# A change to a kernel

A Trainium2 kernel in raw Bass. Each change is traced through the code before it is run; then its result is given, and at the end why.

## The inputs

From the reference program:

~~~python
D_MODEL = 1024
BATCH = 1
SEQ = 512
DEPTH = 2
CHUNK = 64
N_A = DEPTH // 2
N_B = DEPTH - N_A
N_MEM = 256
MEM_HEADS = 4
MEM_HEAD_DIM = D_MODEL // 16
MEM_W = MEM_HEADS * MEM_HEAD_DIM
GM_W = D_MODEL - MEM_W
GM_GROUPS = 6
GM_GC = GM_W // GM_GROUPS
GM_CHUNK = 128
SB_W = D_MODEL - MEM_W
SB_HEAD_DIM = 64
SB_HEADS = SB_W // SB_HEAD_DIM
SB_BLOCK = 128
D_FF = 2816
EPS = 1e-6
kernel_name = "yoco_gmlp_stickbreaking_macaron_memory"
_drawn_inputs = setup_inputs
def setup_inputs(seed: int = 0) -> dict:
    key = jax.random.key(seed)
    ks = iter(jax.random.split(key, 32))
    f32 = jnp.float32
    def w(shape, fan_in):
        return jax.random.normal(next(ks), shape, f32) * (fan_in ** -0.5)
    def gain(shape):
        return 1.0 + 0.02 * jax.random.normal(next(ks), shape, f32)
    return {
        "x": jax.random.normal(next(ks), (BATCH, SEQ, D_MODEL), f32),
        "mem": jax.random.normal(next(ks), (BATCH, N_MEM, D_MODEL), f32),
        "ffn1_norm": gain((DEPTH, D_MODEL)),
        "ffn1_w_gate": w((DEPTH, D_MODEL, D_FF), D_MODEL),
        "ffn1_w_up": w((DEPTH, D_MODEL, D_FF), D_MODEL),
        "ffn1_w_down": w((DEPTH, D_FF, D_MODEL), D_FF),
        "mix_norm": gain((DEPTH, D_MODEL)),
        "ffn2_norm": gain((DEPTH, D_MODEL)),
        "ffn2_w_gate": w((DEPTH, D_MODEL, D_FF), D_MODEL),
        "ffn2_w_up": w((DEPTH, D_MODEL, D_FF), D_MODEL),
        "ffn2_w_down": w((DEPTH, D_FF, D_MODEL), D_FF),
        "mem_norm": gain((D_MODEL,)),
        "w_mem_kv": w((DEPTH, D_MODEL, 2 * MEM_W), D_MODEL),
        "a_w_in": w((N_A, D_MODEL, 2 * GM_W + MEM_W), D_MODEL),
        "a_v_norm": gain((N_A, GM_W)),
        "a_w_spatial": w((N_A, GM_GROUPS, GM_CHUNK, GM_CHUNK), GM_CHUNK),
        "a_b_spatial": gain((N_A, GM_GROUPS, GM_CHUNK)),
        "a_w_out": w((N_A, GM_W + MEM_W, D_MODEL), GM_W + MEM_W),
        "kv_norm": gain((D_MODEL,)),
        "w_kv": w((D_MODEL, 2 * SB_W), D_MODEL),
        "b_w_in": w((N_B, D_MODEL, SB_W + MEM_W), D_MODEL),
        "b_w_out": w((N_B, SB_W + MEM_W, D_MODEL), SB_W + MEM_W),
        "final_norm": gain((D_MODEL,)),
    }
def setup_inputs(seed=0):
    import zlib
    import numpy as np
    out = dict(_drawn_inputs(seed))
    spreads = {}
    factors = {'ffn1_norm': 4.786,
     'mix_norm': 3.402,
     'ffn2_norm': 6.236,
     'mem_norm': 8.0,
     'a_v_norm': 6.907,
     'a_b_spatial': 6.236,
     'kv_norm': 31.04,
     'final_norm': 7.94}
    for name, (base, spread) in spreads.items():
        noise = np.random.default_rng([zlib.crc32(name.encode()), seed]).standard_normal(out[name].shape)
        drawn = base * np.exp(spread * noise) if base else spread * noise
        out[name] = __import__('jax').numpy.asarray(drawn.astype(out[name].dtype))
    for name, factor in factors.items():
        out[name] = (out[name] * factor).astype(out[name].dtype)
    return out
~~~

## The kernel

This version passes the check below. Parts that the changes do not touch are left out, as marked.

~~~python
from contextlib import ExitStack
import concourse.bass as bass
from concourse import mybir
F32 = mybir.dt.float32
F32R = mybir.dt.float32r
I32 = mybir.dt.int32
ACT = mybir.ActivationFunctionType
ALU = mybir.AluOpType
AXX = mybir.AxisListType.X
P = 128
D = 1024
T = 512
NM = 256
FF = 2816
DK = D // P
TT = T // P
MT = NM // P
MW = 256
MH, HD = 4, 64
HALF = T // 2
GW = D - MW
GK = GW // P
SH = GW // HD
CH = 64
EPS = 1e-6
SCALE = HD ** -0.5
UC = 256
# ... lines 28 to 30 left out
class Plan:
    def __init__(self):
        self.size = []
        def take(k, size=UNIT):
            first = len(self.size)
# ... lines 36 to 50 left out
        self.b_in = take(4)
        self.b_out = take(4)
        self.ffn[1].append(ffn())
        self.total = len(self.size)
PLAN = Plan()
G_MEM, G_FFN1, G_MIX, G_FFN2 = 8, (0, 40), (16, 48), (24, 56)
# ... lines 57 to 68 stand in the diff
        at = [16512]
        def region(kib):
            start = at[0]
            at[0] += int(kib * 1024)
            assert at[0] <= 229344
            return start
        def place(name, shape, offset, dt=F32):
            return nc.alloc_sbuf_tensor_at(name, shape, dt, offset=offset)
        def sem(name):
            return ctx.enter_context(nc.semaphore(name))
        r_x, r_u, r_mid_hi, r_mid_lo = region(16), region(32), region(24), region(24)
        r_raw, r_whi, r_wlo = region(16), region(16), region(16)
        r_tok_a = region(24)
        r_tok_b = r_tok_a + 12288
        r_mem = region(8)
        r_tmp = region(12)
# ... lines 85 to 102 left out
        y_hi = place("y_hi", [P, DK, T], r_mid_hi, F32R)
        y_lo = place("y_lo", [P, DK, T], r_mid_lo, F32R)
# ... lines 105 to 109 left out
        qm_a = place("qm_a", [P, 2, T], r_mid_lo + 16384 + 3072)
        kT = place("kT", [P, GK, T], r_tok_a)
        vB = place("vB", [P, TT, GW], r_tok_b)
        q_first = place("q_first", [P, 4, T], r_mid_hi + 16384)
        q_rest = place("q_rest", [P, 2, T], r_mid_lo + 16384)
        qm_b = place("qm_b", [P, 2, T], r_mid_lo + 16384 + 4096)
# ... lines 116 to 131 stand in the diff
        rms = place("rms", [P, T], r_rms)
# ... lines 133 to 139 stand in the diff
        rms_col = place("rms_col", [P, TT], small + 64)
        st_v = place("st_v", [P, 2, TT], small + 96)
        r_v = place("r_v", [P, TT], small + 160)
# ... lines 143 to 150 stand in the diff
        s_clear, s_const = sem("s_clear"), sem("s_const")
        s_gains_T, s_gains = sem("s_gains_T"), sem("s_gains")
        s_msq, s_mrms, s_mrinv = sem("s_msq"), sem("s_mrms"), sem("s_mrinv")
        s_mnorm, s_mT = sem("s_mnorm"), sem("s_mT")
        s_m_hi, s_m_lo = sem("s_m_hi"), sem("s_m_lo")
        s_xT, s_x0 = sem("s_xT"), sem("s_x0")
        s_raw = [sem("s_raw0"), sem("s_raw1")]
        s_whi, s_wlo = sem("s_whi"), sem("s_wlo")
        s_unit, s_evac = sem("s_unit"), sem("s_evac")
        s_uhi, s_ulo = sem("s_uhi"), sem("s_ulo")
        s_sq, s_acc = sem("s_sq"), sem("s_acc")
        s_ss, s_rms, s_rinv = sem("s_ss"), sem("s_rms"), sem("s_rinv")
        s_ssc, s_rmsc, s_rcol = sem("s_ssc"), sem("s_rmsc"), sem("s_rcol")
        s_silu, s_prod, s_mhi, s_mlo = sem("s_silu"), sem("s_prod"), sem("s_mhi"), sem("s_mlo")
        s_in_ws, s_wsp, s_wsT = sem("s_in_ws"), sem("s_wsp"), sem("s_wsT")
        s_gelu, s_vsq, s_vrms, s_rv, s_vn = sem("s_gelu"), sem("s_vsq"), sem("s_vrms"), sem("s_rv"), sem("s_vn")
        s_mix, s_mixed, s_yg = sem("s_mix"), sem("s_mixed"), sem("s_yg")
        s_gyhi, s_gylo = sem("s_gyhi"), sem("s_gylo")
# ... lines 169 to 176 stand in the diff
        U_MIX, U_KV = (1, 5), 3
        N_FFN = ((0, 2), (3, 5))
        N_MIX, N_FINAL = (1, 4), 6
        N_KV = 3
        ACC = DK + 1
        def mid_base(l, i, part):
            return (2 * l + i) * sum(PARTS) + (PARTS[0] if part else 0)
# ... lines 184 to 196 left out
        def _(sp):
# ... lines 198 to 201 left out
            def load_columns(n, w):
                for j in range(w.shape[1] // UC):
                    load(n + j, 0, rows(w)[:, :, j * UC:(j + 1) * UC], DK)
# ... lines 205 to 244 left out
            sp.dma_start(mem_in[:], a["mem"][0].rearrange("(m p) n -> p m n", p=P)).then_inc(s_in_mem, 16)
# ... lines 246 to 249 left out
            load_columns(PLAN.a_in + 1, a_v[:, 0:UC])
            sp.wait_ge(s_unit, PLAN.mem)
            sp.dma_start(ws_in[:], a["a_w_spatial"][0].rearrange("g t s -> t g s")).then_inc(s_in_ws, 16)
            sp.dma_start(bs[:], a["a_b_spatial"][0].partition_broadcast(P)).then_inc(s_in_ws, 16)
            load_columns(PLAN.a_in + 2, a_v[:, UC:])
            load_columns(PLAN.a_in + 4, a_u)
            load_columns(PLAN.a_out, a["a_w_out"][0])
            load_ffn(0, "ffn2", PLAN.ffn[0][1])
            load_columns(PLAN.kv, a["w_kv"])
# ... lines 259 to 267 stand in the diff
                sp.wait_ge(s_out_a, t + 1)
                sp.dma_start(out[0, t * P:(t + 1) * P, :], y_out[:, t, :]).then_inc(s_out, 16)
            sp.wait_ge(s_out, 16 * TT)
        @block.gpsimd
# ... lines 272 to 286 stand in the diff
                    part = slice(half * (m // 2), (half + 1) * (m // 2))
                    pool.wait_ge(s_whi, i * 2 + (2 * n + half + 1))
                    nc.gpsimd.tensor_tensor(w_lo[:, n % 2, part], raw[:, n % 2, part],
                                            w_hi[:, n % 2, part].bitcast(F32), ALU.subtract).then_inc(s_wlo, 1)
            def lo_until(n, end):
                while n < end:
                    k = 0
                    while n + k < end and PLAN.size[n + k] == PLAN.size[n]:
                        k += 1
                    if k > 1:
                        with pool.Fori(0, k // 2) as j:
                            i = j * 2
                            lo(n, i)
                            lo(n + 1, i)
# ... lines 301 to 311 stand in the diff
        NO_STEPS = (nothing,) * 4
        @block.tensor
        def _(pe):
            def weights(n, i):
                pe.wait_ge(s_wlo, i * 2 + (2 * n + 1))
                if n >= 2:
                    pe.wait_ge(s_evac, i + (n - 1))
            def second_half(n, i):
                pe.wait_ge(s_wlo, i * 2 + (2 * n + 2))
# ... lines 321 to 324 left out
            def unit_T(n, i, o_hi, o_lo, width=T, order=range(DK), ready=None, steps=NO_STEPS):
                weights(n, i)
                wh, wl = whi_v(n, DK), wlo_v(n, DK)
                for j, k in enumerate(order):
# ... lines 329 to 334 left out
                    for c in range(2):
                        cols = slice(c * P, (c + 1) * P)
# ... lines 337 to 340 left out
            def unit_N(n, o_hi, o_lo, tiles=TT, steps=NO_STEPS):
                weights(n, 0)
                wh, wl = whi_v(n, DK), wlo_v(n, DK)
                for t in range(tiles):
                    b, col = bank(n) + t // 2, t % 2 * UC
# ... lines 346 to 440 left out
            def mem_scores(l, h):
                q, done, pair, half = (qm_a, qm_b)[l], MH * l + h, h // 2, h % 2
# ... lines 443 to 446 left out
                for t in range(2):
                    toks = slice((2 * half + t) * P, (2 * half + t + 1) * P)
                    for e in range(2):
                        rows_ = slice(e * HD, (e + 1) * HD)
# ... lines 451 to 453 left out
            def mem_transposes(l, h):
                done = MH * l + h
                pe.wait_ge(s_pm, done + 1)
                if done:
                    pe.wait_ge(s_pylo, done)
                for m in range(MT):
                    for t in range(TT):
                        last = nc.tensor.transpose(ps[:, 6 + m, t * P:(t + 1) * P],
                                                   pm[:, t, m * P:(m + 1) * P], ident[:])
                last.then_inc(s_pt, 1)
            def mem_values(l, h):
                pe.wait_ge(s_pmT, MH * l + h + 1)
                for m in range(MT):
                    for e in range(2):
                        head = h // 2 * 2 + e
                        last = nc.tensor.matmul(ps[e * HD:(e + 1) * HD, 6, 0:HALF],
# ... lines 470 to 487 stand in the diff
                for g in range(GK):
                    last = nc.tensor.transpose(ps[:, 4 + g // 4, g % 4 * P:(g % 4 + 1) * P], ws_in[:, g, :], ident[:])
                last.then_inc(s_wsp, 1)
            def mix(g):
                if g == 0:
                    pe.wait_ge(s_vn, 1)
                    pe.wait_ge(s_wsT, 2)
                    pe.wait_ge(s_pylo, MH)
# ... lines 496 to 506 left out
            unit_T(n + 4, 0, u_hi, u_lo, steps=(lambda: mem_values(0, 3), spatial_weights, nothing, nothing))
            unit_T(n + 5, 0, u_hi, u_lo, steps=(lambda: mix(0), lambda: mix(1), nothing, nothing))
            unit_T(n + 6, 0, u_hi, u_lo, steps=(lambda: mix(2), lambda: mix(3), lambda: mix(4), lambda: mix(5)))
            def y_ready_a(k):
                if k == 6:
                    pe.wait_ge(s_pylo, MH)
                if k < GK:
# ... lines 514 to 521 stand in the diff
            out_proj(PLAN.a_out, y_ready_a)
            ffn(0, 1, PLAN.ffn[0][1])
            n = PLAN.kv
            unit_T(n, 0, u_hi, u_lo, ready=u_ready(U_KV), steps=(nothing, nothing, nothing, lambda: sum_squares(N_KV, True)))
# ... lines 526 to 528 left out
                unit_N(n + 3 + c, u_hi, u_lo)
            ffn(1, 0, PLAN.ffn[1][0])
            n = PLAN.b_in
            unit_T(n, 0, u_hi, u_lo, ready=u_ready(U_MIX[1]), steps=(nothing, nothing, nothing, lambda: sum_squares(N_MIX[1])))
# ... lines 533 to 593 stand in the diff
                if n < 2 * TT - 1:
                    if t == 0:
                        pe.wait_ge(s_xg, TT * (j + 1))
                    if n == TT:
                        pe.wait_ge(s_evac, PLAN.total)
# ... lines 599 to 610 left out
        def _(act):
            def hi_half(n, i, half):
# ... lines 613 to 619 left out
                part = slice(half * (m // 2), (half + 1) * (m // 2))
                nc.scalar.activation(w_hi[:, n % 2, part], raw[:, n % 2, part], ACT.Copy).then_inc(s_whi, 1)
            def hi(n, i=0):
                if n < PLAN.total:
                    hi_half(n, i, 0)
                    hi_half(n, i, 1)
# ... lines 626 to 628 left out
            def root_columns(done, bank=6):
                act.wait_ge(s_ssc, done + 1)
                nc.scalar.activation(rms_col[:], ps[:, bank, 0:TT], ACT.Sqrt, scale=1.0 / D,
                                     bias=eps[:]).then_inc(s_rmsc, 1)
            def chunk_out(k, i, q, gain, norm):
# ... lines 634 to 636 left out
                if norm == N_FINAL:
                    nc.scalar.activation(xg[:, bass.ds(i + k, 1), :], xT[:, bass.ds(i + k, 1), :], ACT.Copy,
                                         scale=act_gain).then_inc(s_xg, 1)
                else:
                    nc.scalar.activation(u_hi[:, bass.ds(i + k, 1), :], xT[:, bass.ds(i + k, 1), :], ACT.Copy,
                                         scale=act_gain).then_inc(s_uhi, 1)
# ... lines 643 to 682 left out
            for k in range(DK):
                act.wait_ge(s_x0, k + 1)
                nc.scalar.activation(u_hi[:, k, :], xT[:, k, :], ACT.Copy,
                                     scale=gains[:, G_FFN1[0] + k:G_FFN1[0] + k + 1]).then_inc(s_uhi, 1)
# ... lines 687 to 695 left out
            def mem_roots():
# ... lines 697 to 704 left out
                nc.scalar.activation(st_v[:, 1, 0:MT], st_v[:, 0, 0:MT], ACT.Sqrt, scale=1.0 / D,
                                     bias=eps[:]).then_inc(s_mrms, 1)
            def mem_high():
                for b in range(DK // 2):
                    act.wait_ge(s_mT, b + 1)
                    for c in range(2):
                        k = 2 * b + c
                        nc.scalar.activation(m_hi[:, k, :], ps[:, 4 + b, c * NM:(c + 1) * NM], ACT.Copy,
                                             scale=gains[:, G_MEM + k:G_MEM + k + 1]).then_inc(s_m_hi, 1)
# ... lines 714 to 719 left out
            def mem_exp(l, h):
# ... lines 721 to 728 left out
                last.then_inc(s_exp, 1)
            def mem_weights_out(l, h):
                act.wait_ge(s_pt, MH * l + h + 1)
                nc.scalar.activation(pmT[:], ps[:, 6:8, :], ACT.Copy).then_inc(s_pmT, 1)
            def mem_y(l, h):
                act.wait_ge(s_pv, MH * l + h + 1)
                toks = slice(h % 2 * HALF, (h % 2 + 1) * HALF)
                nc.scalar.activation(y_hi[:, GK + h // 2, toks], ps[:, 6, 0:HALF], ACT.Copy).then_inc(s_pyhi, 1)
            def mem_heads(l, work):
                mem_exp(l, 0)
                work(0)
                mem_weights_out(l, 0)
                mem_exp(l, 1)
                mem_y(l, 0)
                mem_weights_out(l, 1)
                mem_exp(l, 2)
                work(1)
# ... lines 746 to 758 stand in the diff
            mem_heads(0, values)
            act.wait_ge(s_gelu, 3)
            for t in range(TT):
# ... lines 762 to 766 left out
            nc.scalar.activation(st_v[:, 1, :], st_v[:, 0, :], ACT.Sqrt, scale=1.0 / GW,
                                 bias=eps[:]).then_inc(s_vrms, 1)
            for c in range(3):
                hi(n + 6 + c)
                act.wait_ge(s_evac, n + 4 + c + 1)
# ... lines 772 to 778 left out
            def out_proj(n, gain, norm):
                for c in range(4):
                    hi(n + 2 + c)
                    act.wait_ge(s_evac, n + c + 1)
                    for q in range(2):
                        chunk_out(2 * c + q, 0, q, gain, norm)
# ... lines 785 to 790 left out
            for c in range(1, 5):
                hi(n + 2 + c)
            act.wait_ge(s_unit, n + 6)
            for k in range(DK):
                nc.scalar.activation(u_hi[:, k, :], xT[:, k, :], ACT.Copy,
                                     scale=gains[:, G_FFN1[1] + k:G_FFN1[1] + k + 1]).then_inc(s_uhi, 1)
                if k == 2:
                    hi(n + 7)
            ffn(1, 0, PLAN.ffn[1][0], G_MIX[1], N_MIX[1], None)
# ... lines 800 to 830 stand in the diff
            act.wait_ge(s_rcol, 3)
            for t in range(TT):
                act.wait_ge(s_ft, TT + t + 1)
                nc.scalar.activation(y_out[:, t, T:], ps[:, OUT_BANK[TT + t], :], ACT.Copy,
                                     scale=rcol[:, t:t + 1]).then_inc(s_out_a, 1)
        @block.vector
        def _(dve):
            def tt(dst, x, y, op):
                return nc.vector.tensor_tensor(dst, x, y, op)
            def chunk_in(k, i, q, gain, event, norm):
                if norm != N_FINAL:
                    dve.wait_ge(s_uhi, i + (DK * event + k + 1))
                    nc.vector.scalar_tensor_tensor(
                        u_lo[:, bass.ds(i + k, 1), :], xT[:, bass.ds(i + k, 1), :],
                        gains[:, bass.ds(i + (gain + k), 1)],
                        u_hi[:, bass.ds(i + k, 1), :].bitcast(F32), ALU.mult, ALU.subtract).then_inc(s_ulo, 1)
# ... lines 847 to 858 left out
            def pair(n):
                return ps[:, bank(n):bank(n) + 2, :]
            def by_tokens(n):
                return pair(n).rearrange("p b (h n) -> p (b h) n", h=2)
            def scaled(dst, n):
                dve.wait_ge(s_unit, n + 1)
                tt(dst, pair(n), rinv[:].unsqueeze(1).to_broadcast([P, 2, T]), ALU.mult).then_inc(s_evac, 1)
# ... lines 866 to 868 left out
            def ffn(l, i_ffn, parts, next_gain, next_event, next_norm, norm, first_group=None, before_down=None):
                for part, (f, (gu, dn)) in enumerate(zip(PARTS, parts)):
# ... lines 871 to 891 left out
                    first = 0
# ... lines 893 to 962 left out
            def mem_weights(l, h):
# ... lines 964 to 967 left out
                tt(pm[:], pm[:], tot[:, 1, :].unsqueeze(2).to_broadcast([P, TT, NM]), ALU.mult).then_inc(s_pm, 1)
            def mem_y(l, h):
                dve.wait_ge(s_pyhi, MH * l + h + 1)
                toks = slice(h % 2 * HALF, (h % 2 + 1) * HALF)
                tt(y_lo[:, GK + h // 2, toks], ps[:, 6, 0:HALF],
                   y_hi[:, GK + h // 2, toks].bitcast(F32), ALU.subtract).then_inc(s_pylo, 1)
            def mem_heads(l, work):
                mem_max(l, 0)
                work(0)
                mem_weights(l, 0)
                mem_max(l, 1)
                mem_weights(l, 1)
                mem_y(l, 0)
                mem_max(l, 2)
                work(1)
# ... lines 983 to 994 stand in the diff
            mem_heads(0, values)
            mem_y(0, MH - 1)
            dve.wait_ge(s_wsp, 1)
# ... lines 998 to 1004 left out
            tt(val[:], val[:], r_v[:].unsqueeze(2).to_broadcast([P, TT, GW]), ALU.mult).then_inc(s_vn, 1)
            dve.wait_ge(s_in_ws, 32)
            def gmlp_low(g):
                dve.wait_ge(s_gyhi, g + 1)
                tt(y_lo[:, g, :], t_up[:, g % 2, :], y_hi[:, g, :].bitcast(F32), ALU.subtract).then_inc(s_gylo, 1)
# ... lines 1010 to 1029 left out
            def out_proj(n, gain, event, norm):
                for c in range(4):
                    dve.wait_ge(s_unit, n + c + 1)
                    x_k = xT[:, 2 * c:2 * c + 2, :]
                    tt(x_k, pair(n + c), x_k, ALU.add).then_inc(s_evac, 1)
                    for q in range(2):
                        chunk_in(2 * c + q, 0, q, gain, event, norm)
# ... lines 1037 to 1045 left out
            for k in range(DK):
                dve.wait_ge(s_uhi, DK * U_FFN[1][0] + k + 1)
                nc.vector.scalar_tensor_tensor(u_lo[:, k, :], xT[:, k, :],
                                               gains[:, G_FFN1[1] + k:G_FFN1[1] + k + 1],
                                               u_hi[:, k, :].bitcast(F32), ALU.mult, ALU.subtract).then_inc(s_ulo, 1)
            scaled_columns(vB[:, :, 2 * UC:], n + 5)
            ffn(1, 0, PLAN.ffn[1][0], G_MIX[1], U_MIX[1], N_MIX[1], None)
            n = PLAN.b_in
# ... lines 1054 to 1095 stand in the diff
            for t in range(TT):
                dve.wait_ge(s_ft, t + 1)
                nc.vector.tensor_scalar(y_out[:, t, 0:T], ps[:, OUT_BANK[t], :], rcol[:, t:t + 1], None,
                                        ALU.mult).then_inc(s_out_d, 1)
    return nc
_INS = ["x", "mem", "ffn1_norm", "ffn1_w_gate", "ffn1_w_up", "ffn1_w_down", "mix_norm", "ffn2_norm",
        "ffn2_w_gate", "ffn2_w_up", "ffn2_w_down", "mem_norm", "w_mem_kv", "a_w_in", "a_v_norm",
        "a_w_spatial", "a_b_spatial", "a_w_out", "kv_norm", "w_kv", "b_w_in", "b_w_out", "final_norm"]
# ... lines 1104 to 1119 left out
~~~

## The check

Each version is built for the chip and then run in the instruction-level simulator with its race detector on. The run must end, and the outputs must be finite and agree with the reference within bounds. A version can fail by a data race, a semaphore race, a deadlock, NaN or inf, wrong values, a read of memory that it has not written, or a refusal by the build. The simulator fills memory that was never written with NaN and refuses most reads of bytes that still belong to an earlier tile. The race detector takes semaphore waits and drains, with what follows from them, as order. Queue order serves between TensorE's matmuls and transposes, except in the row-tile case below; on another engine it does not order a compute instruction's write after an earlier compute instruction's read, whatever the distance. It also counts as data races, when nothing orders them, two engines on one PSUM bank and 32-partition quadrant, reads included; two matmuls from different row tiles of one tiling mode into one bank and quadrant; and two Pool instructions in which different Q7 cores both read or both write the same 16 partitions, the cores being counted from each operand's start partition. A wait on an engine's compute instruction covers its earlier compute instructions. Most reads of SBUF or PSUM bytes last written under another tensor's name are refused, padding included.

## Change 1, to the kernel above

~~~diff
--- before.py
+++ after.py
@@ -57,12 +57,14 @@
 G_KV, G_FINAL, G_V = 32, 64, 72
 GAINS = G_V + GK
 Y_ORDER = (0, 1, 2, 3, 6, 7, 4, 5)
-Z_AT = {3: 0, 1: 512, 0: 768, 2: 896}
-ZW = 1280
+A_, B_, C_ = range(3)
+PAIRS = SH // 2
+SLOTS = ((2, 3), (0, 1), (6, 7))
 OUT_BANK = (4, 5, 6, 3, 1, 0, 2, 4)
 def bank(n):
-    return (n % 2 if n < PLAN.b_out else (n + 1) % 2) * 2
-A_AT = {0: 0, 1: 512, 2: 896, 3: 1152}
+    return n % 2 * 2
+def slot(n):
+    return SLOTS[n % 3]
 def trunk_program(nc, a, out):
     ctx = ExitStack()
     with ctx:
@@ -116,16 +118,18 @@
         v_tmp = place("v_tmp", [P, TT, UC], r_tmp)
         pm = place("pm", [P, TT, NM], r_tmp + 4096)
         pmT = place("pmT", [P, MT, T], r_tmp + 8192)
-        z_sb = [place(f"z_sb{q}", [P, ZW], r_u + q * ZW * 4) for q in range(3)] + [place("z_sb3", [P, ZW], r_raw)]
-        assert (PLAN.b_out + 3) % 2 == 0
-        l_sb = place("l_sb", [P, 2, ZW], r_u + 15360)
-        aT = place("aT", [P, 2, ZW], r_tmp)
         xg = place("xg", [P, DK, T], r_u)
         y_out = place("y_out", [P, TT, D], r_mid_hi)
         ident = place("ident", [P, P], region(0.5))
         ones = place("ones", [P, P], region(0.5))
         gains = place("gains", [P, GAINS], region(0.5))
-        mask = place("mask", [P, ZW], region(5))
+        r_sb = region(3)
+        mask = place("mask", [P, P], r_sb)
+        tri = place("tri", [P, P], r_sb + 512)
+        ident_r = place("ident_r", [P, P], r_sb + 1024, F32R)
+        mask_r = place("mask_r", [P, P], r_sb + 1536, F32R)
+        tri_r = place("tri_r", [P, P], r_sb + 2048, F32R)
+        minus_r = place("minus_r", [P, P], r_sb + 2560, F32R)
         rinv = place("rinv", [P, T], region(2))
         ssq = place("ssq", [P, T], region(2))
         r_rms = region(6)
@@ -133,7 +137,19 @@
         sq = place("sq", [P, 2, T], r_rms + 2048)
         v_junk = place("v_junk", [P, GW], r_rms + 2048)
         mem_junk = place("mem_junk", [P, D], r_rms + 2048)
-        s_sb = [place("s_sb0", [P, ZW], r_u + 25600), place("s_sb1", [P, ZW], r_rms)]
+        sp_l = [place("sp_l_a", [P, 2, T], r_tmp), place("sp_l_b", [P, 2, UC], r_rms),
+                place("sp_l_c", [P, 2, T], r_rms + 2048)]
+        def two(name, shape, offsets, dt=F32):
+            return [place(f"{name}{q}", shape, at_, dt) for q, at_ in enumerate(offsets)]
+        sp_hi = [two("sp_hi_a", [P, 2, T], (r_u, r_u + 4096), F32R),
+                 two("sp_hi_b", [P, 2, UC], (r_u + 16384, r_u + 18432), F32R),
+                 two("sp_hi_c", [P, 2, T], (r_u + 24576,), F32R) * 2]
+        sp_lo = [two("sp_lo_a", [P, 2, T], (r_u + 8192, r_u + 12288), F32R),
+                 two("sp_lo_b", [P, 2, UC], (r_u + 20480, r_u + 22528), F32R),
+                 two("sp_lo_c", [P, 2, T], (r_u + 28672,), F32R) * 2]
+        aT = [two("aT_a", [P, 2, T], (r_tmp + 4096, r_tmp + 8192)),
+              two("aT_b", [P, 2, UC], (r_mem + 4096, r_mem + 6144)),
+              two("aT_c", [P, 2, T], (r_mem,)) * 2]
         small = region(0.5)
         eps = place("eps", [P, 1], small)
         rcol = place("rcol", [P, TT], small + 32)
@@ -143,8 +159,13 @@
         top = place("top", [P, 2, TT], small + 192)
         tot = place("tot", [P, 2, TT], small + 256)
         ps = ctx.enter_context(nc.psum_tensor("ps", [P, 8, T], F32))
-        ps_z = ps[:, 0:3, :].rearrange("p b n -> p (b n)")
-        ps_t = ps[:, 3:6, :].rearrange("p b n -> p (b n)")
+        ps_b = ps[:, 4:6, 0:UC]
+        ps_y = ps[:, 4:6, UC:]
+        def ps_of(x, c):
+            if x == B_:
+                return ps_b
+            first = slot(2 * c + (x == C_))[0]
+            return ps[:, first:first + 2, :]
         s_in_gain0, s_in_gain, s_in_mem = sem("s_in_gain0"), sem("s_in_gain"), sem("s_in_mem")
         s_in_w0 = sem("s_in_w0")
         s_in_x = [sem(f"s_in_x{c}") for c in range(DK // 2)]
@@ -169,8 +190,10 @@
         s_sc, s_max, s_top, s_exp, s_tot, s_pm = (sem("s_sc"), sem("s_max"), sem("s_top"), sem("s_exp"),
                                                   sem("s_tot"), sem("s_pm"))
         s_pt, s_pmT, s_pv, s_pyhi, s_pylo = sem("s_pt"), sem("s_pmT"), sem("s_pv"), sem("s_pyhi"), sem("s_pylo")
-        s_z, s_zs, s_abs, s_relu, s_em, s_ln = sem("s_z"), sem("s_zs"), sem("s_abs"), sem("s_relu"), sem("s_em"), sem("s_ln")
-        s_scan, s_w, s_a, s_at, s_aT = sem("s_scan"), sem("s_w"), sem("s_a"), sem("s_at"), sem("s_aT")
+        def sems(name):
+            return [sem(f"{name}_{x}") for x in "abc"]
+        s_z, s_abs, s_em, s_ln, s_sp = sems("s_z"), sems("s_abs"), sems("s_em"), sems("s_ln"), sems("s_sp")
+        s_sphi, s_splo, s_tri, s_a = sems("s_sphi"), sems("s_splo"), sems("s_tri"), sems("s_a")
         s_bv, s_byhi, s_bylo = sem("s_bv"), sem("s_byhi"), sem("s_bylo")
         s_xg, s_ft, s_out_d, s_out_a, s_out = sem("s_xg"), sem("s_ft"), sem("s_out_d"), sem("s_out_a"), sem("s_out")
         U_FFN = ((0, 2), (4, 6))
@@ -259,9 +282,7 @@
             load_ffn(1, "ffn1", PLAN.ffn[1][0])
             load_columns(PLAN.b_in, a["b_w_in"][0][:, GW:])
             load_columns(PLAN.b_in + 1, a["b_w_in"][0][:, 0:GW])
-            load_columns(PLAN.b_out, a["b_w_out"][0][:, 0:3 * UC])
-            sp.wait_ge(s_at, SH)
-            load_columns(PLAN.b_out + 3, a["b_w_out"][0][:, 3 * UC:])
+            load_columns(PLAN.b_out, a["b_w_out"][0])
             load_ffn(1, "ffn2", PLAN.ffn[1][1])
             for t in range(TT):
                 sp.wait_ge(s_out_d, t + 1)
@@ -272,15 +293,21 @@
         def _(pool):
             nc.gpsimd.memset(ident[:], 0.0).then_inc(s_clear, 1)
             nc.gpsimd.memset(ones[:], 1.0)
-            nc.gpsimd.memset(mask[:], 0.0).then_inc(s_clear, 1)
+            nc.gpsimd.memset(mask[:], 0.0)
+            nc.gpsimd.memset(tri[:], -1.0)
+            nc.gpsimd.memset(minus_r[:].bitcast(F32), -1.0).then_inc(s_clear, 1)
             nc.gpsimd.memset(eps[:], EPS)
             pool.wait_ge(s_clear, 2)
             nc.gpsimd.affine_select(out=ident[:], in_=ident[:], compare_op=ALU.not_equal, fill=1.0,
                                     base=0, pattern=[[-1, P]], channel_multiplier=1).then_inc(s_const, 1)
-            for i in range(TT):
-                diag = mask[:, Z_AT[i] + i * P:Z_AT[i] + (i + 1) * P]
-                nc.gpsimd.affine_select(out=diag, in_=diag, compare_op=ALU.is_gt, fill=-1e30,
-                                        base=0, pattern=[[-1, P]], channel_multiplier=1).then_inc(s_const, 1)
+            nc.gpsimd.affine_select(out=mask[:], in_=mask[:], compare_op=ALU.is_gt, fill=-1e30,
+                                    base=0, pattern=[[1, P]], channel_multiplier=-1).then_inc(s_const, 1)
+            nc.gpsimd.affine_select(out=tri[:], in_=tri[:], compare_op=ALU.is_gt, fill=0.0,
+                                    base=1, pattern=[[-1, P]], channel_multiplier=1).then_inc(s_const, 1)
+            pool.wait_ge(s_const, 3)
+            nc.gpsimd.tensor_copy(ident_r[:], ident[:])
+            nc.gpsimd.tensor_copy(mask_r[:], mask[:])
+            nc.gpsimd.tensor_copy(tri_r[:], tri[:]).then_inc(s_const, 1)
             def lo(n, i):
                 m = PLAN.size[n]
                 for half in range(2):
@@ -301,11 +328,20 @@
                     if k % 2:
                         lo(n + k - 1, 0)
                     n += k
-            lo_until(0, PLAN.b_out + 2)
-            for h in range(SH):
-                pool.wait_ge(s_scan, h + 1)
-                nc.gpsimd.tensor_tensor(z_sb[h % 4][:], z_sb[h % 4][:], s_sb[h % 2][:],
-                                        ALU.subtract).then_inc(s_w, 1)
+            def sb_low(x, c):
+                pool.wait_ge(s_sphi[x], c + 1)
+                nc.gpsimd.tensor_tensor(sp_lo[x][c % 2][:], sp_l[x][:], sp_hi[x][c % 2][:].bitcast(F32),
+                                        ALU.subtract).then_inc(s_splo[x], 1)
+            lo_until(0, PLAN.b_out + 1)
+            sb_low(A_, 0)
+            sb_low(B_, 0)
+            for c in range(PAIRS):
+                sb_low(C_, c)
+                if c == 2:
+                    lo_until(PLAN.b_out + 1, PLAN.b_out + 2)
+                if c + 1 < PAIRS:
+                    sb_low(A_, c + 1)
+                    sb_low(B_, c + 1)
             lo_until(PLAN.b_out + 2, PLAN.total)
         def nothing():
             pass
@@ -470,18 +506,115 @@
                                                 mem_v[:, l, m, head * HD:(head + 1) * HD],
                                                 pmT[:, m, e * HALF:(e + 1) * HALF], start=m == 0, stop=m == MT - 1)
                 last.then_inc(s_pv, 1)
+            def q_of(c):
+                return q_rest[:, c - 4, :] if c >= 4 else q_first[:, c, :]
+            def sb_dot(dst, c, e, j, first):
+                rows_ = slice(e * HD, (e + 1) * HD)
+                return nc.tensor.matmul(dst, kT[rows_, c, j * P:(j + 1) * P], q_of(c)[rows_, j * P:],
+                                        start=first, stop=False, skip_group_check=True)
+            def sb_add(dst, w, m):
+                return nc.tensor.matmul(dst, w, m, start=False, stop=True, skip_group_check=True)
+            def both_low(dst, w, x, c, e, cols):
+                sb_add(dst, w, sp_hi[x][c % 2][:, e, cols])
+                return sb_add(dst, w, sp_lo[x][c % 2][:, e, cols])
+            def sb_scores_a(c):
+                if c >= 2:
+                    pe.wait_ge(s_a[C_], c - 1)
+                z = ps_of(A_, c)
+                for e in range(2):
+                    sb_dot(z[:, e, 0:3 * P], c, e, 1, True)
+                for e in range(2):
+                    sb_dot(z[:, e, 3 * P:], c, e, 3, False)
+                for e in range(2):
+                    diag = z[:, e, :].rearrange("p (t n) -> p t n", t=TT)[:, 0:TT:3, :]
+                    last = sb_add(diag, ident_r[:], mask_r[:].unsqueeze(1).to_broadcast([P, 2, P]))
+                last.then_inc(s_z[A_], 1)
+            def sb_scores_b(c):
+                if c:
+                    pe.wait_ge(s_a[B_], c)
+                for e in range(2):
+                    sb_dot(ps_b[:, e, :], c, e, 2, True)
+                for e in range(2):
+                    last = sb_add(ps_b[:, e, 0:P], ident_r[:], mask_r[:])
+                last.then_inc(s_z[B_], 1)
+            def sb_scores_c(c):
+                if c:
+                    pe.wait_ge(s_a[A_], c)
+                else:
+                    pe.wait_ge(s_evac, PLAN.b_in + 4)
+                z = ps_of(C_, c)
+                for e in range(2):
+                    sb_dot(z[:, e, :], c, e, 0, True)
+                for e in range(2):
+                    last = sb_add(z[:, e, 0:P], ident_r[:], mask_r[:])
+                last.then_inc(s_z[C_], 1)
+            BLOCK1, BLOCK3, WHOLE = slice(0, 3 * P), slice(3 * P, T), slice(None)
+            def sb_sums_a(c):
+                z = ps_of(A_, c)
+                pe.wait_ge(s_splo[A_], c + 1)
+                for e in range(2):
+                    both_low(z[:, e, :], tri_r[:], A_, c, e, WHOLE)
+                    both_low(z[:, e, 2 * P:3 * P], minus_r[:], A_, c, e, BLOCK3)
+                pe.wait_ge(s_splo[B_], c + 1)
+                for e in range(2):
+                    last = both_low(z[:, e, P:3 * P], minus_r[:], B_, c, e, WHOLE)
+                last.then_inc(s_tri[A_], 1)
+            def sb_sums_b(c):
+                for e in range(2):
+                    both_low(ps_b[:, e, :], tri_r[:], B_, c, e, WHOLE)
+                    last = both_low(ps_b[:, e, P:], minus_r[:], A_, c, e, BLOCK3)
+                last.then_inc(s_tri[B_], 1)
+            def sb_sums_c(c):
+                pe.wait_ge(s_sp[C_], c + 1)
+                z = ps_of(C_, c)
+                for e in range(2):
+                    both_low(z[:, e, P:], minus_r[:], A_, c, e, BLOCK1)
+                    both_low(z[:, e, 2 * P:], minus_r[:], B_, c, e, WHOLE)
+                    both_low(z[:, e, 3 * P:], minus_r[:], A_, c, e, BLOCK3)
+                pe.wait_ge(s_splo[C_], c + 1)
+                for e in range(2):
+                    last = both_low(z[:, e, :], tri_r[:], C_, c, e, WHOLE)
+                last.then_inc(s_tri[C_], 1)
+            def sb_values(c):
+                for x in (A_, B_, C_):
+                    pe.wait_ge(s_a[x], c + 1)
+                if c:
+                    pe.wait_ge(s_bylo, c)
+                def weigh(j, x, half, cols, first=False):
+                    for e in range(2):
+                        h = 2 * c + e
+                        n = cols.stop - cols.start
+                        last = nc.tensor.matmul(ps_y[e * HD:(e + 1) * HD, half, UC - n:], vB[:, j, h * HD:(h + 1) * HD],
+                                                aT[x][c % 2][:, e, cols], start=first, stop=True, skip_group_check=True)
+                    return last
+                weigh(0, C_, 0, slice(0, UC), True)
+                weigh(0, C_, 1, slice(UC, T), True)
+                weigh(1, A_, 0, slice(0, P))
+                weigh(1, A_, 1, slice(P, 3 * P))
+                weigh(2, B_, 1, slice(0, UC))
+                weigh(3, A_, 1, slice(3 * P, T)).then_inc(s_bv, 1)
             def mem_steps(l):
                 def both(first, second):
                     return lambda: (first(), second())
+                def sb_first():
+                    pe.wait_ge(s_const, 4)
+                    pe.wait_ge(s_evac, PLAN.b_in + 3)
+                    sb_scores_a(0)
+                def sb_second():
+                    pe.wait_ge(s_exp, 2 * MH)
+                    sb_scores_b(0)
                 def scores(h):
                     return lambda: mem_scores(l, h)
                 def transposes(h):
                     return lambda: mem_transposes(l, h)
                 def values(h):
                     return lambda: mem_values(l, h)
+                last_scores, last_values = both(values(1), scores(3)), values(2)
+                if l == 1:
+                    last_scores, last_values = both(last_scores, sb_first), both(last_values, sb_second)
                 return (nothing, nothing, scores(0), nothing,
                         scores(1), transposes(0), both(values(0), scores(2)), transposes(1),
-                        both(values(1), scores(3)), transposes(2), values(2), transposes(3))
+                        last_scores, transposes(2), last_values, transposes(3))
             def spatial_weights():
                 pe.wait_ge(s_in_ws, 32)
                 pe.wait_ge(s_exp, MH)
@@ -514,8 +647,6 @@
                     pe.wait_ge(s_gylo, k + 1)
             def out_proj(n, ready, steps=NO_STEPS):
                 unit_T(n, 0, y_hi, y_lo, order=Y_ORDER, ready=ready, steps=steps)
-                if n == PLAN.b_out:
-                    pe.wait_ge(s_aT, SH)
                 unit_T(n + 1, 0, y_hi, y_lo, order=Y_ORDER)
                 unit_T(n + 2, 0, y_hi, y_lo, order=Y_ORDER)
                 unit_T(n + 3, 0, y_hi, y_lo, order=Y_ORDER)
@@ -533,61 +664,26 @@
             steps = mem_steps(1)
             for c in range(3):
                 unit_T(n + 1 + c, 0, u_hi, u_lo, steps=steps[4 * c:4 * c + 4])
-            def q_of(h):
-                c = h // 2
-                return q_rest[:, c - 4, :] if c >= 4 else q_first[:, c, :]
-            def sb_scores(h):
-                off = h % 2 * HD
-                if h == 0:
-                    pe.wait_ge(s_evac, PLAN.b_in + 4)
-                else:
-                    pe.wait_ge(s_zs, h)
-                for t, k0, k in ((3, 0, 4), (1, 0, 2), (0, 0, 1), (2, 0, 1), (2, 1, 2)):
-                    col = Z_AT[t] + k0 * P
-                    last = nc.tensor.matmul(ps_z[:, col:col + k * P], q_of(h)[off:off + HD, t * P:(t + 1) * P],
-                                            kT[off:off + HD, h // 2, k0 * P:(k0 + k) * P], start=True, stop=True)
-                last.then_inc(s_z, 1)
-            def sb_transposes(h):
-                pe.wait_ge(s_a, h + 1)
-                if h:
-                    pe.wait_ge(s_aT, h)
-                for k in range(TT):
-                    for t in range(k, TT):
-                        col = A_AT[k] + (t - k) * P
-                        last = nc.tensor.transpose(ps_t[:, col:col + P],
-                                                   z_sb[h % 4][:, Z_AT[t] + k * P:Z_AT[t] + (k + 1) * P], ident[:])
-                last.then_inc(s_at, 1)
-            def sb_values(h):
-                pe.wait_ge(s_aT, h + 1)
-                if h == 0:
-                    pe.wait_ge(s_pylo, 2 * MH)
-                if h >= 2:
-                    pe.wait_ge(s_bylo, h - 1)
-                off = h % 2 * HD
-                for k in range(TT):
-                    last = nc.tensor.matmul(ps[off:off + HD, 6 + h % 2, k * P:], vB[:, k, h * HD:(h + 1) * HD],
-                                            aT[:, h % 2, A_AT[k]:A_AT[k] + (TT - k) * P],
-                                            start=k == 0, stop=k == TT - 1)
-                last.then_inc(s_bv, 1)
-            for h in range(SH):
-                if 0 <= h - 4:
-                    sb_transposes(h - 4)
-                sb_scores(h)
-                if h == 0:
-                    mem_values(1, MH - 1)
-                if 0 <= h - 5:
-                    sb_values(h - 5)
-            sb_transposes(SH - 4)
-            sb_values(SH - 5)
-            pe.wait_ge(s_zs, SH)
+            sb_scores_c(0)
+            mem_values(1, MH - 1)
+            pe.wait_ge(s_pylo, 2 * MH)
+            for c in range(PAIRS - 1):
+                sb_sums_a(c)
+                sb_scores_a(c + 1)
+                sb_sums_b(c)
+                if c:
+                    sb_values(c - 1)
+                sb_scores_b(c + 1)
+                sb_scores_c(c + 1)
+                sb_sums_c(c)
+            sb_sums_a(PAIRS - 1)
+            sb_sums_b(PAIRS - 1)
+            sb_values(PAIRS - 2)
             def y_ready_b(k):
-                if k == 4:
-                    sb_values(SH - 1)
                 if k < GK:
-                    pe.wait_ge(s_bylo, 2 * k + 2)
-            def last_heads(h):
-                return lambda: (sb_transposes(h), sb_values(h - 1))
-            out_proj(PLAN.b_out, y_ready_b, (last_heads(SH - 3), last_heads(SH - 2), last_heads(SH - 1), nothing))
+                    pe.wait_ge(s_bylo, k + 1)
+            pe.wait_ge(s_a[C_], PAIRS - 1)
+            out_proj(PLAN.b_out, y_ready_b, (lambda: sb_sums_c(PAIRS - 1), lambda: sb_values(PAIRS - 1), nothing, nothing))
             ffn(1, 1, PLAN.ffn[1][1])
             for n in range(2 * TT):
                 j, t = n // TT, n % TT
@@ -746,13 +842,17 @@
                 mem_y(l, 1)
                 mem_weights_out(l, 2)
                 mem_exp(l, 3)
+                work(3)
                 mem_y(l, 2)
+                work(4)
                 mem_weights_out(l, 3)
                 work(2)
                 mem_y(l, 3)
             n = PLAN.a_in
             hi(n + 2)
             def values(c):
+                if c > 2:
+                    return
                 hi(n + 3 + c)
                 act.wait_ge(s_evac, n + c + 2)
                 nc.scalar.activation(val[:, :, c * UC:(c + 1) * UC], v_tmp[:], ACT.Gelu_apprx_tanh).then_inc(s_gelu, 1)
@@ -800,31 +900,52 @@
             n = PLAN.b_in
             hi(n + 2)
             root(N_MIX[1])
-            mem_heads(1, lambda c: hi(n + 3 + c))
             act.preload_act_table_set("natural_log_exp_and_others")
-            for h in range(SH + 6):
-                if 0 <= h - 4 < SH:
-                    g = h - 4
-                    act.wait_ge(s_at, g + 1)
-                    if g >= 2:
-                        act.wait_ge(s_bv, g - 1)
-                    nc.scalar.activation(aT[:, g % 2, :], ps_t[:, 0:ZW], ACT.Copy).then_inc(s_aT, 1)
-                if 0 <= h - 2 < SH:
-                    g = h - 2
-                    act.wait_ge(s_w, g + 1)
-                    nc.scalar.activation(z_sb[g % 4][:], z_sb[g % 4][:], ACT.Exp).then_inc(s_a, 1)
-                if 0 <= h - 6:
-                    g = h - 6
-                    act.wait_ge(s_bv, g + 1)
-                    off = g % 2 * HD
-                    nc.scalar.activation(y_hi[off:off + HD, g // 2, :], ps[off:off + HD, 6 + g % 2, :],
-                                         ACT.Copy).then_inc(s_byhi, 1)
-                if h < SH:
-                    l = l_sb[:, h % 2, :]
-                    act.wait_ge(s_abs, h + 1)
-                    nc.scalar.activation(l, l, ACT.Exp, scale=-1.0).then_inc(s_em, 1)
-                    act.wait_ge(s_em, h + 1)
-                    nc.scalar.activation(l, l, ACT.Ln, bias=1.0).then_inc(s_ln, 1)
+            def sb_exp(x, c):
+                act.wait_ge(s_abs[x], c + 1)
+                nc.scalar.activation(sp_l[x][:], sp_l[x][:], ACT.Exp, scale=-1.0).then_inc(s_em[x], 1)
+            def sb_log(x, c):
+                act.wait_ge(s_em[x], c + 1)
+                nc.scalar.activation(sp_l[x][:], sp_l[x][:], ACT.Ln, bias=1.0).then_inc(s_ln[x], 1)
+            def sb_out(x, c):
+                act.wait_ge(s_tri[x], c + 1)
+                used = c if x == C_ else c - 1
+                if used > 0:
+                    act.wait_ge(s_bv, used)
+                nc.scalar.activation(aT[x][c % 2][:], ps_of(x, c), ACT.Exp).then_inc(s_a[x], 1)
+            def sb_y(c):
+                act.wait_ge(s_bv, c + 1)
+                nc.scalar.activation(y_hi[:, c, :].rearrange("p (b n) -> p b n", b=2), ps_y, ACT.Copy).then_inc(s_byhi, 1)
+            def sb_begin(part):
+                if part == 3:
+                    sb_exp(A_, 0)
+                    sb_log(A_, 0)
+                elif part == 4:
+                    sb_exp(B_, 0)
+                    sb_log(B_, 0)
+                elif part < 2:
+                    hi(n + 3 + part)
+            mem_heads(1, sb_begin)
+            sb_exp(C_, 0)
+            sb_log(C_, 0)
+            for c in range(PAIRS):
+                sb_out(A_, c)
+                sb_out(B_, c)
+                if c + 1 < PAIRS:
+                    sb_exp(A_, c + 1)
+                    sb_log(A_, c + 1)
+                if c:
+                    sb_y(c - 1)
+                if c == 1:
+                    hi(PLAN.b_out + 1)
+                if c + 1 < PAIRS:
+                    sb_exp(B_, c + 1)
+                    sb_log(B_, c + 1)
+                    sb_exp(C_, c + 1)
+                sb_out(C_, c)
+                if c + 1 < PAIRS:
+                    sb_log(C_, c + 1)
+            sb_y(PAIRS - 1)
             out_proj(PLAN.b_out, G_FFN2[1], N_FFN[1][1])
             ffn(1, 1, PLAN.ffn[1][1], G_FINAL, N_FINAL, N_FFN[1][1])
             root_columns(2, bank=7)
@@ -983,12 +1104,16 @@
                 mem_weights(l, 2)
                 mem_y(l, 1)
                 mem_max(l, 3)
+                work(3)
                 mem_weights(l, 3)
                 mem_y(l, 2)
+                work(4)
                 work(2)
             n = PLAN.a_in
             scaled(qm_a[:], n)
             def values(c):
+                if c > 2:
+                    return
                 if c:
                     dve.wait_ge(s_gelu, c)
                 scaled_columns(v_tmp[:], n + 1 + c)
@@ -1054,42 +1179,60 @@
             inverse(N_MIX[1])
             scaled(qm_b[:], n)
             q_parts = (q_first[:, 0:2, :], q_first[:, 2:4, :], q_rest[:])
-            mem_heads(1, lambda c: scaled(q_parts[c], n + 1 + c))
-            dve.wait_ge(s_const, 1 + TT)
-            for h in range(SH + 6):
-                if h < SH:
-                    z, l, s = z_sb[h % 4][:], l_sb[:, h % 2, :], s_sb[h % 2][:]
-                    dve.wait_ge(s_z, h + 1)
-                    if h == 3:
-                        dve.wait_ge(s_wlo, 2 * (PLAN.b_out + 2))
-                    if h >= 4:
-                        dve.wait_ge(s_at, h - 3)
-                    nc.vector.scalar_tensor_tensor(z, ps_z[:, 0:ZW], SCALE, mask[:], ALU.mult,
-                                                   ALU.add).then_inc(s_zs, 1)
-                    dve.wait_ge(s_zs, h + 1)
-                    nc.vector.tensor_scalar(l.bitcast(I32), z.bitcast(I32), 0x7FFFFFFF, None,
-                                            ALU.bitwise_and).then_inc(s_abs, 1)
-                if 0 <= h - 1 < SH:
-                    g = h - 1
-                    dve.wait_ge(s_ln, g + 1)
-                    dve.wait_ge(s_relu, g + 1)
-                    for t in range(TT):
-                        c0, c1 = Z_AT[t], Z_AT[t] + (t + 1) * P
-                        l_t, s_t = l_sb[:, g % 2, c0:c1][:, ::-1], s_sb[g % 2][:, c0:c1][:, ::-1]
-                        last = nc.vector.tensor_tensor_scan(s_t, l_t, s_t, 0.0, ALU.add, ALU.add)
-                    last.then_inc(s_scan, 1)
-                if h < SH:
-                    if h >= 2:
-                        dve.wait_ge(s_w, h - 1)
-                    nc.vector.tensor_scalar(s, z, 0.0, None, ALU.max).then_inc(s_relu, 1)
-                if h == 0:
-                    mem_y(1, MH - 1)
-                if 0 <= h - 6:
-                    g = h - 6
-                    dve.wait_ge(s_byhi, g + 1)
-                    off = g % 2 * HD
-                    tt(y_lo[off:off + HD, g // 2, :], ps[off:off + HD, 6 + g % 2, :],
-                       y_hi[off:off + HD, g // 2, :].bitcast(F32), ALU.subtract).then_inc(s_bylo, 1)
+            def queries(c):
+                dve.wait_ge(s_unit, n + 2 + c)
+                nc.vector.scalar_tensor_tensor(q_parts[c], pair(n + 1 + c), SCALE,
+                                               rinv[:].unsqueeze(1).to_broadcast([P, 2, T]), ALU.mult,
+                                               ALU.mult).then_inc(s_evac, 1)
+            def sb_abs(x, c):
+                dve.wait_ge(s_z[x], c + 1)
+                if c:
+                    dve.wait_ge(s_splo[x], c)
+                nc.vector.tensor_scalar(sp_l[x][:].bitcast(I32), ps_of(x, c).bitcast(I32), 0x7FFFFFFF, None,
+                                        ALU.bitwise_and).then_inc(s_abs[x], 1)
+            def sb_plus(x, c):
+                dve.wait_ge(s_ln[x], c + 1)
+                nc.vector.scalar_tensor_tensor(sp_l[x][:], ps_of(x, c), 0.0, sp_l[x][:], ALU.max,
+                                               ALU.add).then_inc(s_sp[x], 1)
+            def sb_high(x, c):
+                dve.wait_ge(s_sp[x], c + 1)
+                used = c if x == C_ else c - 1
+                if used > 0:
+                    dve.wait_ge(s_tri[C_], used)
+                nc.vector.tensor_copy(sp_hi[x][c % 2][:], sp_l[x][:]).then_inc(s_sphi[x], 1)
+            def sb_y(c):
+                dve.wait_ge(s_byhi, c + 1)
+                tt(y_lo[:, c, :].rearrange("p (b n) -> p b n", b=2), ps_y,
+                   y_hi[:, c, :].bitcast(F32).rearrange("p (b n) -> p b n", b=2), ALU.subtract).then_inc(s_bylo, 1)
+            def sb_begin(part):
+                if part == 3:
+                    sb_abs(A_, 0)
+                elif part == 4:
+                    sb_abs(B_, 0)
+                    sb_plus(A_, 0)
+                    sb_plus(B_, 0)
+                else:
+                    queries(part)
+            mem_heads(1, sb_begin)
+            sb_high(A_, 0)
+            sb_high(B_, 0)
+            sb_abs(C_, 0)
+            mem_y(1, MH - 1)
+            for c in range(PAIRS):
+                sb_plus(C_, c)
+                sb_high(C_, c)
+                if c + 1 < PAIRS:
+                    sb_abs(A_, c + 1)
+                    sb_plus(A_, c + 1)
+                    sb_high(A_, c + 1)
+                    sb_abs(B_, c + 1)
+                if c:
+                    sb_y(c - 1)
+                if c + 1 < PAIRS:
+                    sb_abs(C_, c + 1)
+                    sb_plus(B_, c + 1)
+                    sb_high(B_, c + 1)
+            sb_y(PAIRS - 1)
             out_proj(PLAN.b_out, G_FFN2[1], U_FFN[1][1], N_FFN[1][1])
             ffn(1, 1, PLAN.ffn[1][1], G_FINAL, None, N_FINAL, N_FFN[1][1])
             inverse_columns(2)
~~~

### Trace

1. The hunks in order.
- Constants: `Z_AT`, `ZW` and `A_AT` go. `SLOTS` of PSUM bank pairs arrives, and `bank(n)` becomes `n % 2 * 2`.
- Placement: `z_sb`, `l_sb`, `s_sb` and the old `aT` go. `mask`, `tri` and the F32R constants sit in a 3 KiB region instead of 5. `sp_l`, `sp_hi`, `sp_lo` and `aT` alias r_tmp, r_rms, r_u and r_mem.
- PSUM: `ps_b` is `ps[:, 4:6, 0:UC]`, `ps_y` is `ps[:, 4:6, UC:]`; A and C use `slot`.
- Semaphores become lists per a, b, c.
- SP loads all of `b_out` at once, without the `s_at` wait.
- Pool: new constants, and `sb_low`.
- PE: scores, sums and values per head pair, plus new `mem_steps`; `out_proj` loses its `s_aT` wait.
- ACT: `work(3)`, `work(4)`, guards in `values`, and the exp/log/out/y loop.
- DVE: the same hooks, `queries`, and the abs/plus/high/y loop.

2. Bank hand-over into the new phase. The removed assert `(PLAN.b_out + 3) % 2 == 0` held, so b_out is odd, and b_in = b_out - 4 is odd too. Unit b_in+2 uses banks 2,3 and b_in+3 uses banks 0,1. `sb_scores_a(0)` writes slot(0) = (2,3) after `s_evac` reaches b_in+3, which is the evacuation of b_in+2. `sb_scores_c(0)` writes slot(1) = (0,1) after b_in+4. Both are closed by those waits. A(1) takes slot(2) = (6,7), which held the memory heads; before the loop stands `pe.wait_ge(s_pylo, 2 * MH)`.

3. Could the memory-head interleave deadlock? PE issues `scores(3)` and then `sb_scores_a(0)`. DVE runs `mem_max(3)`, then `work(3)` = `sb_abs(A_, 0)`, which needs s_z[A] = 1. ACT runs `mem_exp(3)`, then `sb_exp(A_, 0)`, which needs that abs. PE's `sb_second` needs s_exp = 8, given by `mem_exp(3)`, before the A exponent. DVE's `work(4)` needs s_z[B] = 1 and s_ln of A and B, and ACT supplies those after `mem_y(2)`. `queries(2)` follows and needs only the end of unit b_in+3. No cycle appears.

4. Constants. Pool copies `ident_r`, `mask_r` and `tri_r` after `s_const` 3, and the last copy makes it 4; PE waits for 4. `minus_r` is a memset covered by the `s_clear` increment that Pool itself awaits before those selects. All four F32R names are written under their own names. The mask keeps queries strictly after keys in the transposed layout, as `[[1, P]]` with multiplier -1 and `is_gt` give.

5. The SBUF chain for one block. `sb_abs` c>0 waits `s_splo[x] >= c`, so Pool has finished reading `sp_l`. Exp waits s_abs, Ln waits s_em, plus waits s_ln, and high waits s_sp. `sp_hi` lies in r_u; the first write, `sb_high(A_, 0)`, is on DVE after `queries(2)` waited `s_unit` b_in+4, so PE has finished with the normalised input. For double-buffered A and B at c = 2, the wait is `s_tri[C_] >= 1`, which covers all sums of pair 0. That chain holds.

6. The r_mem reuse by `aT_b` and `aT_c`: the first write is `sb_out`, after s_tri of pair 0, which PE issues after `mem_values(1, MH - 1)`. PE completes matmuls in program order by the Trainium skill's TensorE page, so the memory values have been read by then.

7. PSUM banks 4 and 5 now carry two things. `ps` is [P, 8, 512] fp32, so each index of dim 1 is one 2 KiB bank. `ps_b` takes bytes 0 to 1023 and `ps_y` bytes 1024 to 2047 of the same banks 4 and 5, on all 128 partitions. Question: can PE write one half while ACT or DVE reads the other? The PSUM page of the Trainium skill says that two engines collide on one bank and quadrant even at disjoint columns, reads against reads included.

8. First trip, c = 0 on PE: `sb_sums_a(0)`, `sb_scores_a(1)`, `sb_sums_b(0)`, then no values, then `sb_scores_b(1)`, which waits `s_a[B_] >= 1`. That is ACT's `sb_out(B_, 0)`, the last reader of `ps_b`. Nothing in the new phase has touched `ps_y` yet. This trip is ordered.

9. Trip c = 1: PE issues `sb_sums_b(1)`, which raises s_tri[B] to 2, and at once `sb_values(0)`. Its waits are `s_a[x] >= 1` for each x; `if c:` is false for pair 0. Then it writes `ps_y`, banks 4 and 5, all quadrants (e = 0 and 1 give partitions 0-63 and 64-127). ACT meanwhile runs `sb_out(B_, 1)`, which starts once s_tri[B] is 2 and reads `ps_of(B_, 1)` = `ps_b`, banks 4 and 5. Its completion is s_a[B] = 2, and `sb_values(0)` waits only for 1. Does s_a[A] or s_a[C] close it? Value 1 of each belongs to pair 0, and on ACT `sb_out(C_, 0)` precedes `sb_out(B_, 1)`. Nothing puts `sb_out(B_, 1)` before or after `sb_values(0)`.

10. Same trip, second pair. After `sb_values(0)` raises s_bv to 1, PE goes to `sb_scores_b(2)`, waiting `s_a[B_] >= 2`, and writes `ps_b`. ACT's `sb_y(0)` waits s_bv 1 and reads `ps_y`. In ACT's program it stands after `sb_out(B_, 1)`, so s_a[B] = 2 says nothing about it. PE write and ACT read in banks 4 and 5 are again unordered. DVE's `sb_abs(B_, 2)` reads `ps_b` after s_z[B] = 3, likewise not ordered with ACT's `sb_y(0)`.

11. A middle trip, c = 3: `sb_values(2)` waits s_a >= 3 and `s_bylo >= 2`; `sb_out(B_, 3)` makes s_a[B] = 4. The same gap remains. On the last trip `sb_sums_b(5)` is followed directly by `sb_values(4)`, with waits of 5, while `sb_out(B_, 5)` reads. DVE's `sb_y` against `sb_sums_b` is ordered, by contrast: `sb_sums_a(c)` on the same queue waits `s_splo[B_] >= c + 1`, which follows `sb_high(B_, c)` and thereby DVE's `sb_y(c - 2)`.

12. Weighing. Values stay right as arithmetic, since columns are disjoint and the pending groups have finished before another first matmul clears bits. The fault is therefore the unordered use of shared banks, absent a wait on any schedule from pair 1 onward. The steps before it showed no deadlock, refusal or unwritten read. The forecast is a PSUM bank conflict, first between `sb_values(0)` and `sb_out(B_, 1)`.

Verdict before the run: it fails with a data race (chance of passing: 4 in 100).

### Result

The version failed with a data race.

~~~text
PsumBankConflict: PSUM bank conflict (core 0): Activation READ(ps) and the earlier PE WRITE(ps) both use PSUM bank 4, partitions 0-31, and nothing orders them: the earlier instruction is PE instruction #6556 and engine Activation is only synchronized with PE instructions through #6551.
Prior Instruction I-4842 :  PE Matmult out=[dt.float32@ps_set+2432:[[4096, 64], [1, 128]]] in=[dt.float32@aT_a0_113_set:[[1024, 128], [1, 128]], dt.float32@vB_76_set+768:[[3072, 128], [1, 64]]] start_tensor_calc=False stop_tensor_calc=True tile_size=(128, 64) tile_position=(0, 0) 
Current Instruction I-7138 : ACT Activation wait:S[s_tri_b]>=2 out=[dt.float32@aT_b1_116_set:[[512, 128], [1, 512]]] in=[dt.float32@ps_set+2048:[[4096, 128], [512, 2], [1, 256]], 0, 1, 0] func=ActivationFunctionType.Exp  update:S[s_a_b]++1
~~~

## Trying a fix

Step 9 found it: ps_set+2432 with aT_a0 is `weigh(1, A_, 0, slice(0, P))` in `sb_values(0)`, PE #6556; the Activation awaiting s_tri_b 2 into aT_b1 is `sb_out(B_, 1)`, synchronized through #6551. Both halves need orders; step 10's needs `sb_y` before `sb_abs` too.

~~~diff
--- before.py
+++ after.py
@@ -533,4 +533,6 @@
                 if c:
                     pe.wait_ge(s_a[B_], c)
+                if c > 1:
+                    pe.wait_ge(s_bylo, c - 1)
                 for e in range(2):
                     sb_dot(ps_b[:, e, :], c, e, 2, True)
@@ -578,5 +580,5 @@
             def sb_values(c):
                 for x in (A_, B_, C_):
-                    pe.wait_ge(s_a[x], c + 1)
+                    pe.wait_ge(s_a[x], min(c + 1 + (x == B_), PAIRS))
                 if c:
                     pe.wait_ge(s_bylo, c)
@@ -1226,8 +1228,8 @@
                     sb_plus(A_, c + 1)
                     sb_high(A_, c + 1)
-                    sb_abs(B_, c + 1)
                 if c:
                     sb_y(c - 1)
                 if c + 1 < PAIRS:
+                    sb_abs(B_, c + 1)
                     sb_abs(C_, c + 1)
                     sb_plus(B_, c + 1)
~~~

Values of pair c now follow `sb_out(B_, c + 1)`, and scores of B for pair c follow DVE's `sb_y(c - 2)`, hence ACT's. The risk is a cycle: DVE's `sb_y` had stood behind `sb_abs(B_, c + 1)`, so it moves ahead; ACT's `sb_y` needs only A's exponent chain and `s_bv`. The last count caps at PAIRS, which `sb_out(B_, 5)` supplies. A fault in unprinted lines or the later phases could still show, but the recounted orders close. Chance of passing: 85 in 100.

The patched version passed the check.

The run confirms that the patched order ends the race without a deadlock; it was not run on a chip. The patch cures the fault, but no hunk was tested alone. It gives up the overlap of `sb_values(c)` with `sb_out(B_, c + 1)`. The other order, `sb_out(B_, c)` awaiting `s_bv` c, was not run and would give up the same overlap. "needs only A's exponent chain" is false: ACT's `sb_y` also stands behind `sb_out(A_, c)` and `sb_out(B_, c)`, which wait `s_tri`.

## Why change 1 failed

What decides the case is the rule of one PSUM bank and quadrant for one engine at a time, which comes from the check and the Trainium skill's PSUM page; disjoint columns do not lift it. Before the change, scores lay in banks 0 to 2, transposes in 3 to 5 and values in 6 and 7, so no bank held two of these regions.

A run on a chip would be harmed when the two overlap: that page measures `PSUM_COLLISION` and wrong reads for a TensorE write against a ScalarE read, disjoint columns included (this kernel not run there).

The trace in hindsight. The forecast was right, and step 9 decided it. Step 3 has one slip: "ACT supplies those after `mem_y(2)`". The logarithm of A is in `work(3)`, before ACT's `mem_y(2)`; only that of B, in `work(4)`, comes after. The absence of a cycle there stands.

Step 6 rests on left-out lines for what r_mem holds. Step 10's second fault, `sb_scores_b(2)` and `sb_abs(B_, 2)` against ACT's `sb_y(0)`, follows from the printed waits, but the failing run stopped before it. The patched version orders that pair too, through `s_bylo` and the moved `sb_y`; since both orders were added in one run, the pass does not show the second fault by itself.

To carry over. When a change packs two PSUM regions into one bank by columns, check every pair of engines on that bank and quadrant, reads against reads included, for an order that follows from waits, treating the disjoint columns as the same memory, and follow each semaphore value to the loop trip that raises it.
